# A change to a kernel

A Trainium2 kernel in raw Bass. Each change is traced through the code before it is run; then its result is given, and at the end why.

## The inputs

From the reference program:

~~~python
D_MODEL = 1024
BATCH = 1
SEQ = 256
DEPTH = 1
CHUNK = 64
N_MEM = 256
EPS = 1e-6
NEG_INF = -1e30
N_NORMS = 6
BRANCH_DIM = D_MODEL // 2
N_BRANCH = 3
HEAD_DIM = 64
A_Q_HEADS = BRANCH_DIM // HEAD_DIM
A_KV_HEADS = 2
A_GROUP = A_Q_HEADS // A_KV_HEADS
A_Q_DIM = A_Q_HEADS * HEAD_DIM
A_KV_DIM = A_KV_HEADS * HEAD_DIM
WINDOW = 128
WINDOW_CHUNKS = WINDOW // CHUNK
ATT_BLOCK = 128
SGU_CHUNK = 128
SGU_GROUPS = 4
SGU_DIM = BRANCH_DIM
SGU_GROUP_DIM = SGU_DIM // SGU_GROUPS
POOL_WINDOWS = (2, 4, 8, 16)
POOL_GROUPS = 4
POOL_DIM = BRANCH_DIM
POOL_GROUP_DIM = POOL_DIM // POOL_GROUPS
IN_SIZES = (A_Q_DIM, A_KV_DIM, A_KV_DIM, SGU_DIM, SGU_DIM, POOL_DIM, N_BRANCH * D_MODEL)
IN_DIM = A_Q_DIM + 2 * A_KV_DIM + 2 * SGU_DIM + POOL_DIM + N_BRANCH * D_MODEL
MEM_HEADS = 4
MEM_HEAD_DIM = 128
MEM_DIM = MEM_HEADS * MEM_HEAD_DIM
D_FF = 4 * D_MODEL
DEPTH_2 = 2
N_A = DEPTH_2 // 2
N_B = DEPTH_2 - N_A
N_HEADS = D_MODEL // HEAD_DIM
N_META = 16
BLOCK = 128
CONV_WIDTH = 3
def setup_inputs(seed=0):
    out = dict(first_inputs(seed))
    for name, value in second_inputs(seed + 1).items():
        if name != "x":
            out[name + "_2"] = value
    return out
def setup_inputs(seed=0):
    import zlib
    import numpy as np
    out = dict(_drawn_inputs(seed))
    spreads = {}
    factors = {'attn_sinks': 8.0,
     'norm_mix_g_2': 5.196,
     'norm_ffn_g_2': 4.959,
     'ffn_conv_b_2': 8.0,
     'rw_w1_2': 8.0,
     'rw_w2_2': 8.0,
     'rw_a0_2': 4.356,
     'rw_a1_2': 4.645,
     'rw_a2_2': 4.725,
     'rw_lnx_g_2': 64.0,
     'rw_lnx_b_2': 64.0,
     'kv_norm_g_2': 26.658,
     'final_norm_g_2': 8.082}
    for name, (base, spread) in spreads.items():
        noise = np.random.default_rng([zlib.crc32(name.encode()), seed]).standard_normal(out[name].shape)
        drawn = base * np.exp(spread * noise) if base else spread * noise
        out[name] = __import__('jax').numpy.asarray(drawn.astype(out[name].dtype))
    for name, factor in factors.items():
        out[name] = (out[name] * factor).astype(out[name].dtype)
    return out
~~~

## The kernel

This version passes the check below. Parts that the changes do not touch are left out, as marked.

~~~python
from contextlib import ExitStack
import numpy as np
import concourse.bass as bass
from concourse import mybir
ALU = mybir.AluOpType
ACT = mybir.ActivationFunctionType
F32 = mybir.dt.float32
AX_X = mybir.AxisListType.X
P = 128
D = 1024
KT = D // P
S = 256
META = 16
L = S + META
RING = 8
BLK = 8 * P
# ... lines 17 to 19 left out
GB = 4
N_QKV, N_SU, N_SV, N_PC, N_GATE = 6, 4, 4, 4, 24
# ... lines 22 to 31 left out
FIRST = {}
_n = 0
for _name, _count in STREAM:
    FIRST[_name] = _n
# ... lines 36 to 45 left out
N_COLS = _n
CH = 64
LEVELS = (2, 4, 8, 16, 32)
NC = 5
# ... lines 50 to 85 left out
CONSTS, CONST_AT = shape_constants()
class Chain:
    def __init__(self, eng, sem):
        self.eng, self.sem, self.n, self.loop = eng, sem, 0, None
# ... lines 90 to 100 left out
        self.sem, self.names, self.next = sem, names.split(), 0
# ... lines 102 to 105 left out
    def wait(self, eng, name, it=None):
# ... lines 107 to 123 left out
def program(nc, stream, x_t, mem_t, meta_t, cols_d, consts_d, sinks_d, ws_t, b_sp, w_pool,
            w1_d, a1_d, g1_d, w2_d, a2_d, g2_d, out_t):
    with ExitStack() as ctx:
        def sem(name):
            return ctx.enter_context(nc.semaphore(name))
        ring = ctx.enter_context(nc.sbuf_tensor("ring", [P, RING, BLK], F32))
        consts = ctx.enter_context(nc.sbuf_tensor("consts", [P, CONSTS.shape[1]], F32))
        cols = ctx.enter_context(nc.sbuf_tensor("cols", [P, N_COLS], F32))
        res = ctx.enter_context(nc.sbuf_tensor("res", [P, KT, L], F32))
        small = ctx.enter_context(nc.sbuf_tensor("small", [P, 64], F32))
        rs = ctx.enter_context(nc.sbuf_tensor("rs", [P, L], F32))
        width = (212863 // 4) - (RING * BLK + CONSTS.shape[1] + N_COLS + KT * L + 64 + L) - 16
        width -= width % 8
        arena = ctx.enter_context(nc.sbuf_tensor("arena", [P, width], F32))
        ps = ctx.enter_context(nc.psum_tensor("ps", [P, 8, 512], F32))
        def const(name, rows=P):
            a, b = CONST_AT[name]
            return consts[0:rows, a:b]
        def col(name, k, rows=P):
            return cols[0:rows, COLS[name] + k:COLS[name] + k + 1]
        def col_wide(name, k, n, t):
            a = COLS[name] + k
            return cols[:, a:a + n].unsqueeze(2).to_broadcast([P, n, t])
        def over(a, n):
            return a.unsqueeze(1).to_broadcast([P, n, a.shape[1]])
        ident = const("ident")
        xr = res[:, :, META:L]
# ... lines 151 to 156 left out
        qkv = one.take(N_QKV, S)
# ... lines 158 to 166 left out
        lora_at = one.at
        ya, yb, yc = one.take(4, S), one.take(4, S), one.take(4, S)
        merged = one.take(KT, S)
        memn = one.take(KT, S)
        sq_at = one.at
        sq = one.take(KT, S)
        y1 = arena[:, one.at:one.at + KT * S].rearrange("p (a b) -> p a b", a=KT)
        win_a, win_b = one.take(4, L), one.take(4, L)
        memk, memv = one.take(4, S), one.take(2, 512)
        qm = one.take(4, S)
        om = su
        wst, wpl = one.take(4, P), one.take(4, P)
        bsp = one.take(512)
# ... lines 180 to 192 stand in the diff
        at_t, at_tc, at_o, at_y = sem("at_turned"), sem("at_turned_copied"), sem("at_out"), sem("ya_done")
        sg_n, sg_t, sg_tc, sg_o, sg_y = (sem("sgu_normed"), sem("sgu_turned"), sem("sgu_turned_copied"),
                                         sem("sgu_out"), sem("yb_done"))
        pl_w, pl_o, pl_y = sem("pooled"), sem("pool_out"), sem("yc_done")
        mm_s, mm_m, mm_p, mm_n, mm_t, mm_tc, mm_o, mm_y = [sem("mem_" + s) for s in (
            "scores", "max", "exp", "norm", "turned", "turned_copied", "out", "done")]
        yg_done, res_up = sem("y_scaled"), sem("res_updated")
        sq_part, norm_part = sem("squared_slices"), sem("normed_slices")
        halves, normed0, up_sq = sem("half_blocks_used"), sem("mem_normed"), sem("up_squared")
# ... lines 202 to 206 left out
        def arrived(eng, b, it=None):
            v = 16 * (b // RING + 1)
            eng.wait_ge(landed[b % RING], v if it is None else it * 16 + v)
# ... lines 210 to 244 left out
        tmt = [two.take(KT, CH) for _ in range(NC)]
        two.at = lw_at
        tm = [two.take(KT, CH) for _ in range(2)]
        ysb = [two.take(KT, CH) for _ in range(2)]
# ... lines 249 to 272 left out
        HALF = [slice(0, CH), slice(CH, P)]
        def span_of(c):
            t0 = 0 if c == 0 else META + CH * (c - 1)
            return t0, META if c == 0 else CH
        def levels_of(c):
# ... lines 278 to 285 stand in the diff
        uu_ready, u_lower, u_upper = sem("u_ready"), sem("u_lower"), sem("u_upper")
        p_ready, state_done = sem("state_gain"), sem("state_done")
        o_ready, o_copied = sem("chunk_out"), sem("chunk_out_copied")
# ... lines 289 to 295 left out
        def take_wait(eng):
            eng.sem_inc(passed, 1)
        def gps(n, w=L):
            return ps[:, n, 0:w]
        def second_sync(sp):
            for i in range(4):
                if i < 3:
                    sp.wait_ge(norm_part, 3 * 7 + i + 1)
                else:
                    sp.wait_ge(normed, 9)
                sp.dma_start(out_t[:, 2 * i:2 * i + 2, :], hf[:, 2 * i:2 * i + 2, META:L]).then_inc(stored, 16)
            sp.wait_ge(stored, 16 * 4)
# ... lines 308 to 406 left out
        def ffn_tensor(pe, mm, tiles, total, name, squares, norm):
            total(6, sqb, KT, L, name, squares=squares)
            up, down = name + "_up", name + "_down"
            pe.sem_inc(ev[up], GB)
            tiles(up, FIRST[up], 2 * F2, hf, L, norm=norm)
            pe.wait_ge(ev[up], GB + 2 * F2)
            pe.wait_ge(ffm, 2 + F2 if name == "ffa" else 4 + 2 * F2)
            pe.sem_inc(ev[down], GB)
            for n in range(KT):
                pe.wait_ge(ev[down], n + 1)
                for q in range(F2B):
# ... lines 418 to 422 left out
                    last.then_inc(used, 1)
        def chunk_tensor(pe, mm):
# ... lines 425 to 438 left out
                                          bk[HALF[p], s, q, toks(c)], ar[HALF[p], :, q, toks(c)])
                    last.then_inc(gram_ready, 1)
# ... lines 441 to 469 stand in the diff
                        mm(ps[r, 2 * (c % 2) + 1, q * CH:(q + 1) * CH], tmt[c][r, q, :], ysb[c % 2][r, q, :])
# ... lines 471 to 477 stand in the diff
                else:
                    pe.wait_ge(akv_copied, c)
                    pe.wait_ge(low_copied, 2 * c)
                if c < NC - 1:
# ... lines 482 to 501 left out
            def recall(c):
                pe.wait_ge(state_done, c)
                for q, p in pairs:
                    r = HALF[p]
# ... lines 506 to 512 stand in the diff
                    pe.wait_ge(rhs_done, c)
                for q, p in pairs:
                    r = HALF[p]
                    last = mm(ps[r, 4, q * CH:(q + 1) * CH], tmt[c][r, q, :],
# ... lines 517 to 678 left out
        def second_scalar(act, link, f, root, squares_of_res):
# ... lines 680 to 689 left out
            for j in range(24):
# ... lines 691 to 700 left out
                if j < 8:
                    ins = f(lw[:, n, :], src, ACT.Sigmoid, bias=col("w0", n))
                elif j < 16:
                    ins = f(bb[:, n, :], src, ACT.Sigmoid, bias=col("a0", n))
                else:
                    ins = cp(gg[:, n, :], src)
# ... lines 707 to 713 left out
            for n in range(KT):
                act.wait_ge(ev["exp_kk"], GB + 16 + n + 1)
                ins = f(kkn[:, n, :], kkn[:, n, :], ACT.Identity, scale=col("lnx_g", n), bias=col("lnx_b", n))
# ... lines 717 to 726 left out
        def ffn_scalar(act, f, root, name, layer, which):
# ... lines 728 to 732 left out
            def pair(m, it=None):
                for s in (2 * m, 2 * m + 1):
                    add = (lambda v: v) if it is None else (lambda v: it * 8 + v)
# ... lines 736 to 750 left out
        def chunk_scalar(act):
            f, cp = nc.scalar.activation, nc.scalar.copy
            def turn(c):
                if c < NC - 1:
# ... lines 755 to 757 left out
                    for p in range(2):
                        src = ps[:, 6 + p, :].rearrange("p (q j) -> p q j", q=KT)
                        if c:
                            ins = cp(low[c % 2][:, :, p, :], src)
                        else:
                            ins = f(low[0][:, :, p, :], src, ACT.Copy, scale=const("meta_rows")[:, 0:1])
# ... lines 764 to 807 left out
        def second_vector(dve, link, v, tt, stt, ts, inverse_root, residual, normed_to, take):
# ... lines 809 to 834 left out
            for q in range(KT):
                ins = v.tensor_tensor_scan(cum[:, q, :], const("scan"), lw[:, q, :], 0.0, ALU.mult, ALU.add)
# ... lines 837 to 913 left out
        def ffn_vector(dve, link, tt, stt, normed_to, add_to_res, name, layer, which):
# ... lines 915 to 919 left out
            def pair(m, it=None):
                add = (lambda x: x) if it is None else (lambda x: it * 8 + x)
                addp = (lambda x: x) if it is None else (lambda x: it * 4 + x)
                for s in (2 * m, 2 * m + 1):
                    dve.wait_ge(ffc, add(layer * 2 * F2 + s + 1))
                    for back, tap in ((1, 1), (2, 0)):
# ... lines 926 to 928 left out
                        ins = stt(out=c, in0=ps[:, s % GB, 0:L - back], scalar=w, in1=c, op0=ALU.mult,
# ... lines 930 to 932 left out
                        else:
                            ins.then_inc(ev[name + "_up"], 1)
                dve.wait_ge(ev[name + "_up"], add(GB + 2 * m + 2))
# ... lines 936 to 946 left out
        def chunk_vector(dve, link, v, tt, cpv):
            def blocks(bank):
                return ps[:, bank, :].rearrange("p (q j) -> p q j", q=KT)
            ident = over(const("ident64"), KT)
            def grams(c):
                for hq in range(2):
                    dve.wait_ge(gram_ready, 2 * c + hq + 1)
                    for p in range(2):
                        tt(gram[c][:, 4 * hq:4 * hq + 4, p, :],
                           ps[:, 4 + 2 * hq + p, :].rearrange("p (q j) -> p q j", q=4),
                           over(const("causal" if c else "causal0"), 4), ALU.mult).then_inc(gram_masked, 1)
# ... lines 958 to 982 stand in the diff
                tt(rhs_, akv[c % 2], blocks(4), ALU.add).then_inc(rhs_done, 1)
            def lower(c):
                dve.wait_ge(uu_ready, c + 1)
                cpv(uv[c % 2][HALF[0], :, 0, :], ps[HALF[0], 4, :].rearrange("p (q j) -> p q j", q=KT)
                    ).then_inc(u_lower, 1)
            def gain(c):
# ... lines 989 to 993 left out
                else:
                    tt(states[0], blocks(4), d, ALU.mult).then_inc(state_done, 1)
# ... lines 996 to 1114 left out
            at = bass.ds(it * 2 + u, 1)
            stage_keys(g, u % 2, at)
            stage_queries(g, u % 2, at)
# ... lines 1118 to 1126 stand in the diff
            with sp.Fori(0, turns) as i:
                for s in range(RING):
                    sp.wait_ge(used, i * RING + (s + 1))
                    sp.dma_start(ring[:, s, :], stream[bass.ds(i * RING + (RING + s), 1)].rearrange(
                        "o p c -> p (o c)")).then_inc(landed[s], 16)
            for b in range(RING + turns * RING, N_BLOCKS):
                sp.wait_ge(used, b - RING + 1)
                sp.dma_start(ring[:, b % RING, :], stream[b]).then_inc(landed[b % RING], 16)
            second_sync(sp)
        @block.tensor
# ... lines 1137 to 1144 stand in the diff
                    pe.wait_ge(e, j + 1 if it is None else it * RING + (j + 1))
                    for k in range(KT):
                        if callable(norm) and s == 0:
# ... lines 1148 to 1154 stand in the diff
                if turns:
                    with pe.Fori(0, turns) as it:
                        for s in range(RING):
                            body(s, it)
                for s in range(turns * RING, n):
                    body(s)
            def slice_done(part, whole, which, k):
                if k in (0, 2, 4):
                    pe.wait_ge(part, 3 * which[0] + k // 2 + 1)
                elif k == 6:
                    pe.wait_ge(whole, which[1])
            def total(bank, src, n, t, which, matrix="mean", squares=None):
                for k in range(n):
                    if squares:
# ... lines 1169 to 1183 stand in the diff
                    r = slice(64 * kv, 64 * kv + 64)
# ... lines 1185 to 1191 stand in the diff
            for t in range(4):
                for kv in range(2):
                    r = slice(64 * kv, 64 * kv + 64)
                    last = mm(ps[:, 4 + kv, t * P:(t + 1) * P], qkv[r, t, 0:P], qkv[r, 4, 0:P])
            last.then_inc(at_s, 1)
            pe.wait_ge(sqd, 3)
            total(6, tmp, 4, S, "sgu")
# ... lines 1199 to 1201 left out
            tiles("gate", FIRST["in"] + 26, 16, h, S, j0=8)
            pe.wait_ge(at_n, 1)
            pe.wait_ge(at_m, 2)
            pe.wait_ge(rooted, 3)
# ... lines 1206 to 1211 left out
            pe.wait_ge(ev["gate"], GB + 24)
# ... lines 1213 to 1219 left out
            for g in range(4):
                last = mm(ps[:, 2 + g // 2, (g % 2) * S:(g % 2 + 1) * S], wpl[:, g, :], pcp[:, g, META:L])
            last.then_inc(pl_o, 1)
            pe.wait_ge(at_tc, 2)
            pe.wait_ge(at_n, 2)
            for e in range(8):
# ... lines 1226 to 1232 stand in the diff
                    mm(o, svt[:, c, g * P:(g + 1) * P], wst[:, g, :], True, False)
                    last = mm(o, const("ones", 1), bsp[0:1, g * P:(g + 1) * P], False, True)
            last.then_inc(sg_o, 1)
            pe.wait_ge(at_tc, 3)
            for kv in range(2):
                o = ps[64 * kv:64 * kv + 64, 0, :]
                vs = slice(64 * kv, 64 * kv + 64)
# ... lines 1240 to 1247 left out
            pe.sem_inc(ev["branch"], GB)
            for u in range(24):
# ... lines 1250 to 1252 left out
                pe.wait_ge(ev["branch"], u + 1)
# ... lines 1254 to 1258 left out
                last.then_inc(used if u % 2 else halves, 1)
            pe.wait_ge(ev["branch"], GB + 24)
            pe.wait_ge(merged_done, 1)
            pe.sem_inc(ev["out"], GB)
            tiles("out", FIRST["out"], 8, merged, S)
            pe.wait_ge(sqd, 4)
# ... lines 1265 to 1267 left out
            pe.wait_ge(normed0, 1)
            pe.sem_inc(ev["mem_k"], GB)
            tiles("mem_k", FIRST["mem_kv"], 4, memn, S)
# ... lines 1271 to 1282 left out
            pe.sem_inc(ev["mem_q"], GB)
            tiles("mem_q", FIRST["mem_q"], 4, h, S)
# ... lines 1285 to 1305 left out
            pe.sem_inc(ev["mem_o"], GB)
            for j in range(8):
# ... lines 1308 to 1310 left out
                pe.wait_ge(ev["mem_o"], j + 1)
# ... lines 1312 to 1315 left out
                last.then_inc(used if j % 2 else halves, 1)
            pe.wait_ge(sqd, 6)
            total(6, sq, KT, S, "ym")
            total(7, sq, KT, S, "hf", squares=(1, 7))
            pe.wait_ge(ev["mem_o"], GB + 8)
            pe.sem_inc(ev["up"], GB)
            tiles("up", FIRST["up"], FF, h, S, norm=(2, 3))
            pe.wait_ge(ev["up"], GB + FF)
            pe.wait_ge(up_sq, GB + FF)
            pe.sem_inc(ev["down"], GB)
            with pe.Fori(0, KT // 2) as it:
                for j in range(2):
                    pe.wait_ge(ev["down"], it * 2 + (j + 1 + GB - 2))
                    for q in range(4):
# ... lines 1330 to 1334 left out
                        last.then_inc(used, 1)
            pe.wait_ge(sqd, 8)
            total(6, sq, KT, S, "yf")
            second_tensor(pe, mm, tiles, total)
        @block.scalar
        def _(act):
            link = Chain(act, act_chain)
            f = nc.scalar.activation
# ... lines 1343 to 1362 stand in the diff
                    f(qkv[:, j, :], src, ACT.Copy).then_inc(ev["qkvs"], 1)
                elif j < 14:
# ... lines 1365 to 1370 stand in the diff
            act.wait_ge(at_m, 1)
            for e in range(8):
                link(f(sc1[:, e, :], sc1[:, e, :], ACT.Exp, bias=small[:, 16 + e:17 + e],
                       accum_out=small[:, 24 + e:25 + e]))
            f(small[:, 32:40], small[:, 32:40], ACT.Exp).then_inc(at_p, 1)
            act.wait_ge(at_m, 2)
            for e in range(8):
                link(f(sc0[:, e, :], sc0[:, e, :], ACT.Exp, bias=small[:, 40 + e:41 + e],
                       accum_out=small[:, 48 + e:49 + e]))
            f(small[:, 56:64], small[:, 56:64], ACT.Exp).then_inc(at_p, 1)
            root(6, S, scale=2.0, which=3)
            with act.Fori(0, 2) as it:
                for s in range(8):
# ... lines 1384 to 1389 stand in the diff
                    last = nc.scalar.copy(pt1[:, c, 4 * q:4 * q + 4, :], ps[:, 4 + 2 * c + q, :])
            last.then_inc(at_tc, 1)
# ... lines 1392 to 1400 left out
            def squares_of_y(name, n, t, g, sc, sqv=None, ybuf=None, n0=0):
                for j in range(n):
                    act.wait_ge(ev[name], GB + j + 1)
                    ins = f(sq2(sqv)[:, j, :], sq2(ybuf, 1)[:, j, :], ACT.Square)
                    if j < n - 1:
                        link(ins)
                    else:
                        ins.then_inc(sqd, 1)
                        act.wait_ge(sqd, sc)
# ... lines 1410 to 1412 left out
            def squares_of_res(dst, src, done, n0, per=1):
                for i in range(4):
                    act.wait_ge(done, n0 + per * (i + 1))
                    f(dst[:, 2 * i:2 * i + 2, :], src[:, 2 * i:2 * i + 2, :], ACT.Square).then_inc(
# ... lines 1417 to 1423 left out
            for j in range(4):
                act.wait_ge(used, b + j + 1)
# ... lines 1426 to 1428 left out
            for e in range(8):
                ins = f(msc[:, e, :], ps[:, 4 + e // 2, (e % 2) * 256:(e % 2) * 256 + 256], ACT.Exp,
# ... lines 1431 to 1443 left out
            with act.Fori(0, FF // 8) as it:
                for s in range(8):
                    act.wait_ge(used, it * 8 + (b + s + 1))
                    act.wait_ge(up_sq, it * 8 + (s + 1))
                    f(tmp[:, s % 4, :], ps[:, s % GB, 0:S], ACT.Relu).then_inc(ev["up"], 1)
# ... lines 1449 to 1452 left out
        def _(dve):
# ... lines 1454 to 1456 left out
            def inverse_root(which, t):
                dve.wait_ge(rooted, which)
                link(v.reciprocal(rs[:, 0:t], rs[:, 0:t]))
            def residual(which, t, x, yv, up=None):
                dve.wait_ge(yg_done, up)
                inverse_root(which, t)
                for i in range(4):
                    c = slice(2 * i, 2 * i + 2)
                    link(tt(yv[:, c, :], yv[:, c, :], over(rs[:, 0:t], 2), ALU.mult))
                    tt(x[:, c, :], x[:, c, :], yv[:, c, :], ALU.add).then_inc(res_up, 1)
                dve.wait_ge(res_up, 4 * up)
            def normed_to(dst, which, t, n):
                inverse_root(which, t)
                for i in range(4):
                    part = dst[:, 2 * i:2 * i + 2, :]
# ... lines 1472 to 1492 stand in the diff
                ex = small[:, 32 + 24 * r:40 + 24 * r]
                dve.wait_ge(at_s, r + 1)
                per = 512 // nk
                for q in range(8 // per):
                    ins = stt(out=sc[:, per * q:per * q + per, :],
                              in0=ps[:, 4 + q, :].rearrange("p (a b) -> p a b", a=per), scalar=0.125,
                              in1=over(const(mask), per), op0=ALU.mult, op1=ALU.add)
                    link(ins)
                link(v.tensor_reduce(m, sc, AX_X, ALU.max))
                link(tt(m, m, sink_sb, ALU.max))
# ... lines 1503 to 1509 stand in the diff
            v.tensor_copy(vtok, ps[:, 7, 0:S].rearrange("p (a b) -> p a b", a=2)).then_inc(at_tc, 1)
            for r in range(2):
                nk, sc = (2 * P, sc1) if r == 0 else (P, sc0)
                tot = small[:, 24 + 24 * r:32 + 24 * r]
                ex = small[:, 32 + 24 * r:40 + 24 * r]
# ... lines 1515 to 1518 left out
            dve.wait_ge(rooted, 3)
            link(v.reciprocal(rs[:, 0:S], rs[:, 0:S]))
            tt(sv, sv, over(rs[:, 0:S], 4), ALU.mult).then_inc(sg_n, 1)
# ... lines 1522 to 1534 left out
            for u in range(24):
                n, br = u // 3, u % 3
                if u % 2:
                    dve.wait_ge(used, FIRST["branch"] + u // 2 + 1)
# ... lines 1539 to 1541 left out
                if br == 0:
                    tt(merged[:, n, :], g, src, ALU.mult).then_inc(ev["branch"], 1)
                else:
                    tt(tmp[:, br, :], g, src, ALU.mult).then_inc(ev["branch"], 1)
                    dve.wait_ge(ev["branch"], GB + u + 1)
                    ins = tt(merged[:, n, :], merged[:, n, :], tmp[:, br, :], ALU.add)
# ... lines 1548 to 1560 left out
            for c in range(2):
                ins = v.tensor_copy(memv[:, c, :], ps[:, c, :])
# ... lines 1563 to 1571 left out
            ts(small[:, 16:24], small[:, 16:24], -(128 ** -0.5), None, ALU.mult).then_inc(mm_m, 1)
            dve.wait_ge(mm_p, 8)
            link(v.reciprocal(small[:, 24:32], small[:, 24:32]))
            tt(msc, msc, small[:, 24:32].unsqueeze(2).to_broadcast([P, 8, 2 * P]), ALU.mult).then_inc(mm_n, 1)
# ... lines 1576 to 1580 left out
            for j in range(8):
                if j % 2:
                    dve.wait_ge(used, FIRST["mem_o"] + j // 2 + 1)
                else:
                    dve.wait_ge(halves, 12 + j // 2 + 1)
                v.tensor_copy(y1[:, j, :], ps[:, j % GB, 0:S]).then_inc(ev["mem_o"], 1)
# ... lines 1587 to 1589 left out
            dve.sem_inc(up_sq, 4)
            with dve.Fori(0, FF // 8) as it:
                for s in range(8):
                    dve.wait_ge(ev["up"], it * 8 + (GB + s + 1))
# ... lines 1594 to 1596 left out
            with dve.Fori(0, KT // 2) as it:
                for j in range(2):
                    dve.wait_ge(used, it * 8 + (b + 4 * (j + 1)))
                    dve.sem_inc(passed, 1)
                    v.tensor_copy(y1[:, bass.ds(it * 2 + j, 1), :], ps[:, j, 0:S]).then_inc(ev["down"], 1)
            residual(8, S, xr, y1, 3)
            second_vector(dve, link, v, tt, stt, ts, inverse_root, residual, normed_to, take)
        @block.gpsimd
# ... lines 1605 to 1612 stand in the diff
            link(g.tensor_tensor(win_b[:, 3:4, META:L], win_a[:, 3:4, META:L], win_a[:, 3:4, META - 8:L - 8], ALU.add))
            inv = const("inv_cnt").rearrange("p (a b) -> p a b", a=4)
            for k in range(4):
                src = (win_a, win_b)[k % 2]
                link(g.tensor_tensor(src[:, k, META:META + 16], src[:, k, META:META + 16], inv[:, k, :], ALU.mult))
                link(g.tensor_scalar(src[:, k, META + 16:L], src[:, k, META + 16:L], 0.5 ** (k + 1), None, ALU.mult))
                ins = g.tensor_tensor(pcp[:, k, META:L], src[:, k, META:L], pcp[:, k, META:L], ALU.subtract)
                if k < 3:
                    link(ins)
                else:
                    ins.then_inc(pl_w, 1)
# ... lines 1624 to 1639 left out
def kernel(**a):
# ... lines 1641 to 1650 left out
    mem_o = a["w_o_mem"][0].reshape(4, P, 8, P).transpose(2, 1, 0, 3).reshape(4, 2, P, 4 * P)
# ... lines 1652 to 1667 left out
    cols = np.concatenate(columns(
# ... lines 1669 to 1673 left out
    ins = {
        "stream": stream, "x_t": feature_tiles(a["x"][0]), "mem_t": feature_tiles(a["mem"][0]),
        "meta_t": feature_tiles(a["meta_tokens_2"]), "cols": np.ascontiguousarray(cols),
        "consts": CONSTS, "sinks": np.tile(a["attn_sinks"], (P, 1)),
# ... lines 1678 to 1691 left out
~~~

## The check

Each version is built for the chip and then run in the instruction-level simulator with its race detector on. The run must end, and the outputs must be finite and agree with the reference within bounds. A version can fail by a data race, a semaphore race, a deadlock, NaN or inf, wrong values, a read of memory that it has not written, or a refusal by the build. The simulator fills memory that was never written with NaN and refuses most reads of bytes that still belong to an earlier tile. The race detector takes semaphore waits and drains, with what follows from them, as order. Queue order serves between TensorE's matmuls and transposes, except in the row-tile case below; on another engine it does not order a compute instruction's write after an earlier compute instruction's read, whatever the distance. It also counts as data races, when nothing orders them, two engines on one PSUM bank and 32-partition quadrant, reads included; two matmuls from different row tiles of one tiling mode into one bank and quadrant; and two Pool instructions in which different Q7 cores both read or both write the same 16 partitions, the cores being counted from each operand's start partition. A wait on an engine's compute instruction covers its earlier compute instructions. Most reads of SBUF or PSUM bytes last written under another tensor's name are refused, padding included.

## Change 1, to the kernel above

~~~diff
--- before.py
+++ after.py
@@ -180,13 +180,16 @@
         tmp = one.take(4, S)
         msc = sc1
         mpt = pt1
+        hu = arena[:, lora_at:lora_at + KT * S].rearrange("p (a b) -> p a b", a=KT)
         ld_c, ld_x, ld_m, ld_s = sem("ld_consts"), sem("ld_x"), sem("ld_mem"), sem("ld_small")
         landed = [sem(f"landed{i}") for i in range(RING)]
         used = sem("blocks_used")
         act_chain, dve_chain, pool_chain = sem("act_chain"), sem("dve_chain"), sem("pool_chain")
         init_done = sem("init_done")
+        x_scaled, mem_added = sem("x_scaled"), sem("mem_squares_added")
+        ld_cols, ld_rest = sem("ld_cols"), sem("ld_rest")
         ev = {}
-        for name in ("qkvs", "gate", "branch", "out", "mem_k", "mem_v", "mem_q", "mem_o", "up", "down"):
+        for name in ("qfirst", "qkvs", "gate", "branch", "out", "mem_k", "mem_v", "mem_q", "mem_o", "up", "down"):
             ev[name] = sem("ev_" + name)
         sqd, summed, rooted, normed = sem("squared"), sem("summed"), sem("rooted"), sem("normed")
         at_s, at_m, at_p, at_n = sem("at_scores"), sem("at_max"), sem("at_exp"), sem("at_norm")
@@ -278,8 +281,10 @@
             return LEVELS[:3] if c == 0 else LEVELS
         gram_ready, gram_masked = sem("gram_ready"), sem("gram_masked")
         slope_ready = sem("slope_ready")
-        y_ready, y_masked = [sem(f"inv_y{c}") for c in range(NC)], [sem(f"inv_y_masked{c}") for c in range(NC)]
-        u_ready, t_added = [sem(f"inv_u{c}") for c in range(NC)], [sem(f"inv_added{c}") for c in range(NC)]
+        y_ready, y_masked = [sem(f"inv_y{i}") for i in range(2)], [sem(f"inv_y_masked{i}") for i in range(2)]
+        u_ready, t_added = [sem(f"inv_u{i}") for i in range(2)], [sem(f"inv_added{i}") for i in range(2)]
+        def past(c, more):
+            return sum(len(levels_of(d)) + more for d in range(c % 2, c, 2))
         turned, low_copied, v_copied = sem("chunk_turned"), sem("low_copied"), sem("v_copied")
         akv_ready, akv_copied = sem("akv_ready"), sem("akv_copied")
         as_ready, rhs_done = sem("state_read"), sem("rhs_done")
@@ -441,29 +446,29 @@
             def slope(c):
                 bank = 2 * (c % 2)
                 if c >= 2:
-                    pe.wait_ge(t_added[c - 2], 2 + len(levels_of(c - 2)))
+                    pe.wait_ge(t_added[c % 2], past(c, 2))
                 for q, p in pairs:
                     r = HALF[p]
                     last = mm(ps[r, bank, q * CH:(q + 1) * CH], ar[r, 0, q, toks(c)], bk[r, 0, q, toks(c)])
                 last.then_inc(slope_ready, 1)
             def flip(c):
-                pe.wait_ge(y_masked[c], 1)
+                pe.wait_ge(y_masked[c % 2], past(c, 1) + 1)
                 for q, p in pairs:
                     r = HALF[p]
                     last = mm(ps[r, 2 * (c % 2), q * CH:(q + 1) * CH], ysb[c % 2][r, q, :], const("ident64")[r, :])
-                last.then_inc(u_ready[c], 1)
+                last.then_inc(u_ready[c % 2], 1)
             def grow_y(c, m):
                 li = LEVELS.index(m)
-                pe.wait_ge(t_added[c], li + 2)
+                pe.wait_ge(t_added[c % 2], past(c, 2) + li + 2)
                 if li == 0:
                     pe.wait_ge(gram_masked, 4 * c + 4)
                 for q, p in pairs:
                     r = HALF[p]
                     last = mm(ps[r, 2 * (c % 2), q * CH:(q + 1) * CH], gram[c][r, q, p, 0:CH], tm[c % 2][r, q, :])
-                last.then_inc(y_ready[c], 1)
+                last.then_inc(y_ready[c % 2], 1)
             def grow_u(c, m):
                 li = LEVELS.index(m)
-                pe.wait_ge(y_masked[c], li + 2)
+                pe.wait_ge(y_masked[c % 2], past(c, 1) + li + 2)
                 if m != levels_of(c)[-1]:
                     for q, p in pairs:
                         r = HALF[p]
@@ -471,7 +476,7 @@
                 for q, p in pairs:
                     r = HALF[p]
                     last = mm(ps[r, 2 * (c % 2), q * CH:(q + 1) * CH], ysb[c % 2][r, q, :], tmt[c][r, q, :])
-                last.then_inc(u_ready[c], 1)
+                last.then_inc(u_ready[c % 2], 1)
             def turn(c):
                 if c == 0:
                     pe.wait_ge(gram_masked, 4 * NC)
@@ -506,7 +511,7 @@
                     last = mm(ps[r, 4, q * CH:(q + 1) * CH], ar[r, 0, q, toks(c)], states[(c - 1) % 2][r, q, :])
                 last.then_inc(as_ready, 1)
             def solve(c):
-                pe.wait_ge(t_added[c], 2 + len(levels_of(c)))
+                pe.wait_ge(t_added[c % 2], past(c, 2) + 2 + len(levels_of(c)))
                 if c == 0:
                     pe.wait_ge(akv_copied, 1)
                 else:
@@ -958,25 +963,25 @@
             def slope(c):
                 dve.wait_ge(slope_ready, c + 1)
                 if c >= 2:
-                    dve.wait_ge(u_ready[c - 2], 1 + len(levels_of(c - 2)))
+                    dve.wait_ge(u_ready[c % 2], past(c, 1))
                 tt(ysb[c % 2], blocks(2 * (c % 2)), over(const("pairs" if c else "pairs0"), KT),
-                   ALU.mult).then_inc(y_masked[c], 1)
-                dve.wait_ge(y_masked[c], 1)
-                tt(tm[c % 2], ysb[c % 2], ident, ALU.add).then_inc(t_added[c], 1)
+                   ALU.mult).then_inc(y_masked[c % 2], 1)
+                dve.wait_ge(y_masked[c % 2], past(c, 1) + 1)
+                tt(tm[c % 2], ysb[c % 2], ident, ALU.add).then_inc(t_added[c % 2], 1)
             def flip(c):
-                dve.wait_ge(u_ready[c], 1)
-                tt(tmt[c], blocks(2 * (c % 2)), ident, ALU.add).then_inc(t_added[c], 1)
+                dve.wait_ge(u_ready[c % 2], past(c, 1) + 1)
+                tt(tmt[c], blocks(2 * (c % 2)), ident, ALU.add).then_inc(t_added[c % 2], 1)
             def grow_y(c, m):
                 li = LEVELS.index(m)
-                dve.wait_ge(y_ready[c], li + 1)
-                dve.wait_ge(u_ready[c], li + 1)
-                tt(ysb[c % 2], blocks(2 * (c % 2)), over(const(f"level{m}"), KT), ALU.mult).then_inc(y_masked[c], 1)
+                dve.wait_ge(y_ready[c % 2], past(c, 0) + li + 1)
+                dve.wait_ge(u_ready[c % 2], past(c, 1) + li + 1)
+                tt(ysb[c % 2], blocks(2 * (c % 2)), over(const(f"level{m}"), KT), ALU.mult).then_inc(y_masked[c % 2], 1)
             def grow_u(c, m):
                 li = LEVELS.index(m)
-                dve.wait_ge(u_ready[c], li + 2)
+                dve.wait_ge(u_ready[c % 2], past(c, 1) + li + 2)
                 if m != levels_of(c)[-1]:
                     tt(tm[c % 2], tm[c % 2], blocks(2 * (c % 2) + 1), ALU.add)
-                tt(tmt[c], tmt[c], blocks(2 * (c % 2)), ALU.add).then_inc(t_added[c], 1)
+                tt(tmt[c], tmt[c], blocks(2 * (c % 2)), ALU.add).then_inc(t_added[c % 2], 1)
             def recall(c):
                 dve.wait_ge(as_ready, c)
                 dve.wait_ge(akv_copied, c + 1)
@@ -1118,9 +1123,7 @@
         block = ctx.enter_context(nc.Block())
         @block.sync
         def _(sp):
-            sp.dma_start(xr, x_t).then_inc(ld_x, 16)
-            sp.dma_start(consts[:], consts_d).then_inc(ld_c, 16)
-            sp.dma_start(cols[:], cols_d).then_inc(ld_c, 16)
+            sp.dma_start(cols[:], cols_d).then_inc(ld_cols, 16)
             for b in range(RING):
                 sp.dma_start(ring[:, b, :], stream[b]).then_inc(landed[b], 16)
             turns = (N_BLOCKS - RING) // RING
@@ -1137,8 +1140,8 @@
         def _(pe):
             def mm(out, lhs, rhs, start=True, stop=True):
                 return nc.tensor.matmul(out, lhs, rhs, start=start, stop=stop)
-            def tiles(name, b0, n, rhs, t, j0=0, ev_sem=None, norm=None):
-                e = ev_sem or ev[name]
+            def tiles(name, b0, n, rhs, t, j0=0, norm=None, bank0=0):
+                e = ev[name]
                 def body(s, it=None):
                     b, j = b0 + s, j0 + s
                     arrived(pe, b, it)
@@ -1148,7 +1151,7 @@
                             norm(k)
                         elif norm and s == 0:
                             slice_done(norm_part, normed, norm, k)
-                        last = mm(ps[:, j % GB, 0:t], ring[:, b % RING, k * P:(k + 1) * P], rhs[:, k, :],
+                        last = mm(ps[:, bank0 + j % GB, 0:t], ring[:, b % RING, k * P:(k + 1) * P], rhs[:, k, :],
                                   k == 0, k == KT - 1)
                     last.then_inc(used, 1)
                 turns = n // RING if n >= 2 * RING else 0
@@ -1169,15 +1172,21 @@
                         slice_done(sq_part, sqd, squares, k)
                     last = mm(ps[:, bank, 0:t], const(matrix), src[:, k, :], k == 0, k == n - 1)
                 last.then_inc(summed, 1)
-            pe.wait_ge(ld_c, 32)
+            pe.wait_ge(x_scaled, 1)
+            pe.sem_inc(ev["qfirst"], GB)
+            pe.sem_inc(ev["qkvs"], GB)
+            tiles("qfirst", FIRST["in"], 1, hu, S, bank0=4)
             pe.wait_ge(sqd, 1)
-            total(4, sq, KT, S, "mem")
-            pe.wait_ge(sqd, 2)
-            total(5, merged, KT, S, "in")
-            pe.sem_inc(ev["qkvs"], GB)
-            tiles("qkvs", FIRST["in"], 18, h, S, norm=(0, 1))
-            pe.wait_ge(ev["qkvs"], GB + N_QKV)
-            pe.wait_ge(summed, 2)
+            pe.wait_ge(ld_c, 16)
+            total(0, sq, KT, S, "in")
+            tiles("qfirst", FIRST["in"] + 1, 3, hu, S, j0=1, bank0=4)
+            pe.wait_ge(rooted, 1)
+            tiles("qkvs", FIRST["in"] + 4, 14, h, S, norm=(0, 1))
+            pe.wait_ge(ev["qfirst"], GB + 4)
+            pe.wait_ge(mem_added, 1)
+            pe.wait_ge(ld_rest, 32)
+            mm(ps[:, 4, 0:S], const("mean"), y1[:, 0, :]).then_inc(summed, 1)
+            pe.wait_ge(ev["qkvs"], GB + N_QKV - 4)
             pe.wait_ge(rooted, 2)
             for t in range(4):
                 for kv in range(2):
@@ -1185,7 +1194,7 @@
                     last = mm(ps[:, 4 + 2 * kv + t // 2, (t % 2) * 256:(t % 2) * 256 + 256],
                               qkv[r, t, P:S], qkv[r, 4, :])
             last.then_inc(at_s, 1)
-            pe.wait_ge(ev["qkvs"], GB + 18)
+            pe.wait_ge(ev["qkvs"], GB + 14)
             pe.sem_inc(ev["gate"], GB)
             tiles("gate", FIRST["in"] + 18, 8, h, S)
             pe.wait_ge(at_m, 1)
@@ -1226,7 +1235,7 @@
                 last = nc.tensor.transpose(ps[:, 4 + e // 4, (e % 4) * P:(e % 4 + 1) * P], sc0[:, e, :], ident)
             last.then_inc(at_t, 1)
             pe.wait_ge(sg_tc, 1)
-            pe.wait_ge(init_done, 1)
+            pe.wait_ge(init_done, 2)
             for c in range(2):
                 for g in range(4):
                     o = ps[:, 6 + c, g * P:(g + 1) * P]
@@ -1343,20 +1352,22 @@
             def root(bank, t, scale=1.0, which=0):
                 act.wait_ge(summed, which)
                 f(rs[:, 0:t], ps[:, bank, 0:t], ACT.Sqrt, bias=eps_c, scale=scale).then_inc(rooted, 1)
-            act.dma_start(h, mem_t).then_inc(ld_m, 16)
+            act.dma_start(merged, x_t).then_inc(ld_x, 16)
+            act.dma_start(consts[:, 0:3 * P], consts_d[:, 0:3 * P]).then_inc(ld_c, 16)
+            act.dma_start(memn, mem_t).then_inc(ld_m, 16)
+            act.dma_start(consts[:, 3 * P:], consts_d[:, 3 * P:]).then_inc(ld_rest, 16)
+            act.dma_start(xr, x_t).then_inc(ld_rest, 16)
             for dst, src in ((sink_sb, sinks_d), (wst, ws_t), (wpl, w_pool), (bsp[0:1, :], b_sp),
                              (res[:, :, 0:META], meta_t)):
                 act.dma_start(dst, src).then_inc(ld_s, 16)
+            act.wait_ge(ld_x, 16)
+            f(sq, merged, ACT.Square).then_inc(sqd, 1)
+            act.wait_ge(init_done, 1)
+            root(0, S, which=1)
             act.wait_ge(ld_m, 16)
-            f(sq, h, ACT.Square).then_inc(sqd, 1)
-            act.wait_ge(ld_x, 16)
-            f(merged, xr, ACT.Square).then_inc(sqd, 1)
-            act.wait_ge(init_done, 1)
-            root(5, S, which=2)
-            act.wait_ge(normed, 1)
-            root(4, S, which=2)
+            f(y1, memn, ACT.Square).then_inc(sqd, 1)
             b = FIRST["in"]
-            for j in range(18):
+            for j in range(4, 18):
                 act.wait_ge(used, b + j + 1)
                 src = ps[:, j % GB, 0:S]
                 if j < 6:
@@ -1365,6 +1376,9 @@
                     f((su if j < 10 else sv)[:, (j - 6) % 4, :], src, ACT.Gelu_apprx_tanh).then_inc(ev["qkvs"], 1)
                 else:
                     f(pcp[:, j - 14, META:L], src, ACT.Copy).then_inc(ev["qkvs"], 1)
+            act.wait_ge(normed, 1)
+            act.wait_ge(ev["qfirst"], GB + 4)
+            root(4, S, which=2)
             for j in range(8):
                 act.wait_ge(used, b + 18 + j + 1)
                 f(gates[:, j, :], ps[:, j % GB, 0:S], ACT.Sigmoid).then_inc(ev["gate"], 1)
@@ -1384,6 +1398,7 @@
                     act.wait_ge(used, it * 8 + (b + 26 + s + 1))
                     f(gates[:, bass.ds(it * 8 + (8 + s), 1), :], ps[:, s % GB, 0:S],
                       ACT.Sigmoid).then_inc(ev["gate"], 1)
+            act.wait_ge(ld_rest, 32)
             act.wait_ge(at_t, 2)
             for c in range(2):
                 for q in range(2):
@@ -1472,21 +1487,29 @@
                     tt(part, part, over(rs[:, 0:t], 2), ALU.mult).then_inc(norm_part if i < 3 else normed, 1)
             v.memset(small[:, 0:1], EPS)
             v.memset(small[:, 1:2], GN_EPS)
-            v.memset(small[:, 2:3], 1.0)
+            v.memset(small[:, 2:3], 1.0).then_inc(init_done, 1)
+            dve.wait_ge(ld_x, 16)
+            dve.wait_ge(ld_cols, 16)
+            tt(hu, merged, col_wide("g_norm", 0, KT, S), ALU.mult).then_inc(x_scaled, 1)
+            inverse_root(1, S)
+            dve.wait_ge(x_scaled, 1)
+            for i in range(4):
+                c = slice(2 * i, 2 * i + 2)
+                tt(h[:, c, :], hu[:, c, :], over(rs[:, 0:S], 2), ALU.mult).then_inc(norm_part if i < 3 else normed, 1)
+            for j in range(4):
+                dve.wait_ge(used, FIRST["in"] + j + 1)
+                tt(qkv[:, j, :], ps[:, 4 + j, 0:S], rs[:, 0:S], ALU.mult).then_inc(ev["qfirst"], 1)
             dve.wait_ge(ld_s, 16 * 5)
             v.memset(wst[64:P, :, 0:64], 0.0)
             link(v.memset(pcp[:, :, 0:META], 0.0))
+            dve.wait_ge(ld_m, 16)
+            dve.wait_ge(sqd, 2)
+            link(tt(memn, memn, col_wide("g_mem", 0, KT, S), ALU.mult))
+            inverse_root(2, S)
+            tt(memn, memn, over(rs[:, 0:S], KT), ALU.mult).then_inc(normed0, 1)
             v.memset(win_a[:, :, 0:META], 0.0)
             v.memset(win_b[:, :, 0:META], 0.0).then_inc(init_done, 1)
-            dve.wait_ge(ld_m, 16)
-            dve.wait_ge(ld_c, 32)
-            link(tt(memn, h, col_wide("g_mem", 0, KT, S), ALU.mult))
-            dve.wait_ge(ld_x, 16)
-            dve.wait_ge(sqd, 2)
-            link(tt(h, xr, col_wide("g_norm", 0, KT, S), ALU.mult))
-            normed_to(h, 1, S, 1)
-            inverse_root(2, S)
-            tt(memn, memn, over(rs[:, 0:S], KT), ALU.mult).then_inc(normed0, 1)
+            dve.wait_ge(ld_rest, 32)
             for r in range(2):
                 nk, sc, mask = (2 * P, sc1, "att1") if r == 0 else (P, sc0, "att0")
                 m = small[:, 16 + 24 * r:24 + 24 * r]
@@ -1503,7 +1526,7 @@
                 link(tt(ex, sink_sb, m, ALU.subtract))
                 ts(m, m, -1.0, None, ALU.mult).then_inc(at_m, 1)
                 if r == 0:
-                    dve.wait_ge(ev["qkvs"], GB + 14)
+                    dve.wait_ge(ev["qkvs"], GB + 10)
                     tt(tmp, sv, sv, ALU.mult).then_inc(sqd, 1)
                     link(tt(sv, sv, col_wide("g_sgu", 0, 4, S), ALU.mult))
             dve.wait_ge(at_t, 1)
@@ -1605,8 +1628,16 @@
         def _(pool):
             link = Chain(pool, pool_chain)
             g = nc.gpsimd
-            pool.wait_ge(ev["qkvs"], GB + 18)
-            pool.wait_ge(init_done, 1)
+            pool.wait_ge(sqd, 2)
+            for n in (4, 2, 1):
+                ins = g.tensor_tensor(y1[:, 0:n, :], y1[:, 0:n, :], y1[:, n:2 * n, :], ALU.add)
+                if n > 1:
+                    link(ins)
+                else:
+                    ins.then_inc(mem_added, 1)
+            pool.wait_ge(ev["qkvs"], GB + 14)
+            pool.wait_ge(init_done, 2)
+            pool.wait_ge(ld_rest, 32)
             link(g.tensor_tensor(win_a[:, 0:4, META:L], pcp[:, 0:4, META:L], pcp[:, 0:4, META - 1:L - 1], ALU.add))
             link(g.tensor_tensor(win_b[:, 1:4, META:L], win_a[:, 1:4, META:L], win_a[:, 1:4, META - 2:L - 2], ALU.add))
             link(g.tensor_tensor(win_a[:, 2:4, META:L], win_b[:, 2:4, META:L], win_b[:, 2:4, META - 4:L - 4], ALU.add))
~~~

### Trace

**Step 1. The hunks in order.**
- Buffers and semaphores: `hu` is a view of `arena` at `lora_at`, KT*S floats. New semaphores are `x_scaled`, `mem_added`, `ld_cols`, `ld_rest` and `ev["qfirst"]`.
- Chunk inverse: `y_ready`, `y_masked`, `u_ready` and `t_added` shrink from five each to two each, indexed `c % 2`, with offset `past(c, more)`. PE and DVE waits follow.
- Sync: only `cols` is loaded before the ring.
- `tiles`: `bank0` added, `ev_sem` gone.
- PE start: tile 0 on `hu` in bank 4, total "in" in bank 0, tiles 1 to 3 in banks 5 to 7, tiles 4 to 17 on `h`, then one mean matmul of `y1[:, 0, :]` into bank 4. The `init_done` wait becomes 2.
- ACT: DMAs to `merged`, `memn`, split `consts`, `xr`. Squares go to `sq` and `y1`. Roots use banks 0 and 4. Evacuation starts at j=4. There is an `ld_rest` wait later.
- DVE: `hu`, `h`, four q evacuations, `memn` in place, memsets moved.
- Pool: a tree add in `y1`, then new waits.

**Step 2. Inverse semaphore counts.** Per chunk, with n = len(levels_of(c)), DVE adds 1+n to `y_masked` and 2+n to `t_added`, while PE adds 1+n to `u_ready` and n to `y_ready`. n is 3 for c=0 and 5 otherwise.
- c=0: past is 0 and every wait equals the old one.
- c=2: `past(2, 2)` = 5, `past(2, 1)` = 4, `past(2, 0)` = 3. PE `slope(2)` waits `t_added[0]` at 5, the old full count of chunk 0. PE `flip(2)` waits `y_masked[0]` at 5, the mask of `slope(2)`.
- c=4: `past(4, 2)` = 5+7 = 12, and `solve(4)` waits 12+2+5 = 19, the final total.

Could chunk c+2 increment early and satisfy a wait of chunk c? Each semaphore has one incrementing engine, and `slope(c)` on PE waits for all of c-2's `t_added`. DVE `slope` waits `u_ready` at `past(c, 1)`, all of c-2's. The calling schedule is left out, but the buffers `tm[c % 2]` and `ysb[c % 2]` already made the same pairs sequential. The counts agree.

**Step 3. Where `hu` lies.** `lora_at = one.at` stands just before `ya, yb, yc`, so `hu`'s 2048 floats are exactly `ya` and `yb`. Are they written too soon? `hu` readers are PE tiles 0 to 3 and the four DVE products for `h`. PE waits `normed` 1 in `norm=(0, 1)` at k=6, then does attention and SGU outputs, and only afterwards are `ya` and `yb` filled. Both readers precede those writers through PE's signals. All views are of `arena`, so the name is unchanged.

**Step 4. Start on DVE and PE.** `merged` is filled by DMA; DVE waits `ld_x` 16 and `ld_cols` 16, writes `hu`, and increments `x_scaled`. PE waits that, and its tile 0 waits `landed[0]`. `ev["qfirst"]` is 4, so the waits for j=0..3 (1..4) pass at once. Banks are 4, 5, 6, 7 via `bank0 + j % GB`.

`total(0, sq, ...)` waits `sqd` 1 and `ld_c` 16. Does `"mean"` lie in columns 0:3P? `shape_constants` is left out; nothing printed says otherwise. The rest of `consts` is guarded by `ld_rest` 32, which has exactly two DMAs and no partial wait.

ACT waits `init_done` 1, attached to the third memset and covering the EPS memset. `root(0, S, which=1)` waits `summed` 1. DVE waits `rooted` 1, takes the reciprocal through `link`, and waits `x_scaled` itself before reading `hu`. That last wait also orders its later write of `merged` after the read of `merged` in its `hu` product.

**Step 5. Tiles 4 to 17.** For s=0, bank 0: was the root's read finished? `pe.wait_ge(rooted, 1)` closes that bank. s=4 waits `ev["qkvs"]` at 5, the evacuation of j=4 by ACT from bank `4 % 4` = 0. The last, s=13, uses bank 1 and waits 14; ACT j=17 reads bank 1. n=14 is below 16, so no Fori is made. `GB + N_QKV - 4` = 6 means j=4 and 5, k and v. `GB + 10` means j up to 13, all of `sv`. `GB + 14` is the total. The gate phase begins after it.

**Step 6. q evacuations.** DVE waits `used` for each tile and multiplies `ps[:, 4 + j, 0:S]` by `rs`, one PSUM input, 4-byte SBUF output. PE meanwhile touches banks 5 to 7 only ahead of the corresponding `used`, then 0 to 3. Can ACT overwrite `rs`? `act.wait_ge(ev["qfirst"], GB + 4)` and `normed` 1 stand before `root(4, ...)`. Scaling by the root after the projection is algebraically the same result.

**Step 7. Memory norm.** ACT squares `memn` into `y1` and increments `sqd` to 2. Pool waits it: n=4 adds slices 4..7 into 0..3, n=2, then n=1; the first two are linked, and the third sets `mem_added`. All operands are SBUF. PE waits `qfirst` 8, so bank 4 is free, then `mem_added`, and one mean matmul equals the old eight-slice total. `summed` becomes 2, then `rooted` 2. PE waits `rooted` 2 before score matmuls hit bank 4, and banks 5 to 7 were freed by `qfirst` 8.

DVE scales `memn` in place after `sqd` 2, so ACT's read is done; the final product sets `normed0`, which PE awaits.

**Step 8. `y1` against `win_a` and `win_b`.** `y1` covers 2048 of their 2176 floats. The DVE memsets of columns 0:META would destroy partial sums if early. They follow `inverse_root(2, S)`, hence `rooted` 2, `summed` 2, PE's read and Pool's adds. Pool's own window writes wait `init_done` 2, after the same chain. `memk` beyond 2176 is untouched.

**Step 9. Cycle check.** ACT squares memory before its evacuations, so Pool can finish. PE finishes tile 17 with only ACT evacuations, then needs DVE's four q products, which need only `rooted` 1 and `used`. ACT's root 4 then needs PE's `summed` 2. DVE, waiting `rooted` 2, owes nobody anything before that. No loop appears. `sqd` 3 is raised by DVE after its own wait of 2, so no wait can be met by the wrong increment.

**Step 10. Moved guards.** `wst` memset and `ld_s` lead to `init_done` 2, awaited by PE before SGU and by Pool before the `pl_w` work that precedes `wpl` use. `xr` is covered by `ld_rest` on DVE, ACT, PE and Pool. `att1` and `inv_cnt` are covered too. Semaphores fall by 12 and rise by 5.

**Step 11. Weighing.** No printed line gives a fault. The riskiest access is the shared use of `y1` and the windows, closed by `inverse_root(2, S)` before the memsets. Residual risk lies in the unseen order of `CONSTS` and unseen waits on `ld_c`. The forecast is a pass.

Verdict before the run: it passes the check (chance of passing: 88 in 100).

### Result

The version passed the check. It also gave the right result on a Trainium2 chip.

## Why change 1 passed

A near version failed with a semaphore race:

~~~text
SemaphoreRace: DVE (I-6518) waits for semaphore $100 ld_consts >= 16, which can be met by SP (I-52) (incremented it to 16) and also by Activation (I-5394) (incremented it to 32): on hardware the wait may pass after either.
~~~

From that version to this one (the hunks that bear on the fault; 13 others are left out):

~~~diff
--- before.py
+++ after.py
@@ -187,5 +187,6 @@
         act_chain, dve_chain, pool_chain = sem("act_chain"), sem("dve_chain"), sem("pool_chain")
         init_done = sem("init_done")
-        x_scaled, mem_scaled, mem_added = sem("x_scaled"), sem("mem_scaled"), sem("mem_squares_added")
+        x_scaled, mem_added = sem("x_scaled"), sem("mem_squares_added")
+        ld_cols, ld_rest = sem("ld_cols"), sem("ld_rest")
         ev = {}
         for name in ("qfirst", "qkvs", "gate", "branch", "out", "mem_k", "mem_v", "mem_q", "mem_o", "up", "down"):
@@ -1121,5 +1124,5 @@
         @block.sync
         def _(sp):
-            sp.dma_start(cols[:], cols_d).then_inc(ld_c, 16)
+            sp.dma_start(cols[:], cols_d).then_inc(ld_cols, 16)
             for b in range(RING):
                 sp.dma_start(ring[:, b, :], stream[b]).then_inc(landed[b], 16)
@@ -1175,4 +1178,5 @@
             tiles("qfirst", FIRST["in"], 1, hu, S, bank0=4)
             pe.wait_ge(sqd, 1)
+            pe.wait_ge(ld_c, 16)
             total(0, sq, KT, S, "in")
             tiles("qfirst", FIRST["in"] + 1, 3, hu, S, j0=1, bank0=4)
@@ -1351,6 +1356,6 @@
             act.dma_start(consts[:, 0:3 * P], consts_d[:, 0:3 * P]).then_inc(ld_c, 16)
             act.dma_start(memn, mem_t).then_inc(ld_m, 16)
-            act.dma_start(consts[:, 3 * P:], consts_d[:, 3 * P:]).then_inc(ld_m, 16)
-            act.dma_start(xr, x_t).then_inc(ld_m, 16)
+            act.dma_start(consts[:, 3 * P:], consts_d[:, 3 * P:]).then_inc(ld_rest, 16)
+            act.dma_start(xr, x_t).then_inc(ld_rest, 16)
             for dst, src in ((sink_sb, sinks_d), (wst, ws_t), (wpl, w_pool), (bsp[0:1, :], b_sp),
                              (res[:, :, 0:META], meta_t)):
@@ -1481,8 +1488,7 @@
             v.memset(small[:, 0:1], EPS)
             v.memset(small[:, 1:2], GN_EPS)
-            v.memset(small[:, 2:3], 1.0)
-            v.memset(win_b[:, :, 0:META], 0.0).then_inc(init_done, 1)
+            v.memset(small[:, 2:3], 1.0).then_inc(init_done, 1)
             dve.wait_ge(ld_x, 16)
-            dve.wait_ge(ld_c, 16)
+            dve.wait_ge(ld_cols, 16)
             tt(hu, merged, col_wide("g_norm", 0, KT, S), ALU.mult).then_inc(x_scaled, 1)
             inverse_root(1, S)
~~~

The easiest place to break is the start, where loads from two queues finish in either order. DVE's first product reads `merged` and `cols`, so its wait must mean that `cols` has landed. Here `sp.dma_start(cols[:], cols_d).then_inc(ld_cols, 16)` is the only increment of `ld_cols`, and `dve.wait_ge(ld_cols, 16)` can be met by nothing else. The first piece of `consts` alone raises `ld_c`, on which PE waits 16 before `total(0, sq, KT, S, "in")`.

The near version's SP load of `cols` and ACT load of `consts[:, 0:3 * P]` both raised `ld_c`, and DVE waited for 16. The message names that pair: SP (I-52) brings `ld_consts` to 16, Activation (I-5394) to 32, and DVE's wait (I-6518) can be met by either. The rule comes from the message and the check. The DMA page of the Trainium skill supports it: two DMAs in flight on one semaphore can fill each other's count, and nothing orders them across the DMA engines. The kernel before the change also put two loads on `ld_c`, but waited for 32, the sum of both.

`ld_rest` also has two loads, and every printed wait asks for 32. The inverse semaphores, cut from five to two of each kind, hold because each has one incrementing engine and `past(c, more)` adds the earlier chunks' exact counts.

The trace in hindsight. The forecast was right. Step 4 came nearest to the deciding point: it paired `ld_cols` 16 and `ld_c` 16 with their waits and noted that `ld_rest` 32 has exactly two DMAs. It did not ask what `ld_cols` being separate from `ld_c` prevents, which is the near version's fault. Recounted: `solve(4)` waits 12+2+5 = 19; the semaphores fall from 20 to 8 and five are added; the windows hold 2176 floats against 2048 in `y1`. Step 4's doubt whether `"mean"` lies in the first 3P columns rested on the left-out `shape_constants`; the pass settles it, as it does the unseen calling order of the chunks in step 2.

To carry over. When loads are split or moved between queues, list every DMA that raises each semaphore: a wait below the sum of their increments does not say which one landed, unless the increments it leaves out are ordered after the wait or after those it counts. Without such an order, give a load its own semaphore or wait for the full sum.
